# A change to a kernel

A Trainium2 kernel in Tile. Each change is traced through the code before it is run; then its result is given, and at the end why.

## The reference

~~~python
import math
import jax, jax.numpy as jnp
from jax import lax
import numpy as np
D_MODEL = 1024
BATCH = 1
SEQ = 1024
DEPTH = 1
CHUNK = 64
D_MIX = D_MODEL
SB_HEADS = 8
SB_HEAD_DIM = 64
D_SB = SB_HEADS * SB_HEAD_DIM
CONV_GROUPS = 8
D_CONV = D_MIX - D_SB
CONV_WIDTH = 3
D_FF = 2816
Q_BLOCK = 128
EPS = 1e-6
D_IN = 3 * D_SB + 3 * D_CONV
kernel_name = "hybrid_stickbreaking_shortconv_macaron"
def rmsnorm(x, g):
    xf = x.astype(jnp.float32)
    y = xf * lax.rsqrt(jnp.mean(xf * xf, axis=-1, keepdims=True) + EPS)
    return (y * g.astype(jnp.float32)).astype(x.dtype)
def swiglu(h, w_gate, w_up, w_down):
    return (jax.nn.silu(h @ w_gate) * (h @ w_up)) @ w_down
def stick_breaking_attention(q, k, v):
    b, h, s, d = q.shape
    n_blk = s // Q_BLOCK
    scale = 1.0 / math.sqrt(d)
    kf = k.astype(jnp.float32)
    vf = v.astype(jnp.float32)
    key_pos = jnp.arange(s)
    q_blocks = q.reshape(b, h, n_blk, Q_BLOCK, d).transpose(2, 0, 1, 3, 4)
    def one_block(args):
        q_blk, blk = args
        z = jnp.einsum('bhqd,bhkd->bhqk', q_blk.astype(jnp.float32), kf) * scale
        q_pos = blk * Q_BLOCK + jnp.arange(Q_BLOCK)
        strict = key_pos[None, :] < q_pos[:, None]
        log_beta = jax.nn.log_sigmoid(z)
        log_keep = jnp.where(strict, log_beta - z, 0.0)
        later = lax.cumsum(log_keep, axis=3, reverse=True) - log_keep
        a = jnp.where(strict, jnp.exp(log_beta + later), 0.0)
        return jnp.einsum('bhqk,bhkd->bhqd', a, vf)
    out = lax.map(one_block, (q_blocks, jnp.arange(n_blk)))
    return out.transpose(1, 2, 0, 3, 4).reshape(b, h, s, d).astype(q.dtype)
def short_conv_mixer(gate_b, gate_c, u, conv_w, conv_b):
    s = u.shape[1]
    xc = gate_c * u
    pad = jnp.pad(xc, ((0, 0), (CONV_WIDTH - 1, 0), (0, 0)))
    y = conv_b
    for i in range(CONV_WIDTH):
        y = y + pad[:, i:i + s, :] * conv_w[i]
    return gate_b * y
def hybrid_mixer(h, w_in, conv_w, conv_b, sb_out_norm, conv_out_norm, w_out):
    b, s, _ = h.shape
    proj = h @ w_in
    q, k, v, gate_b, gate_c, u = jnp.split(
        proj, [D_SB, 2 * D_SB, 3 * D_SB, 3 * D_SB + D_CONV, 3 * D_SB + 2 * D_CONV], axis=-1)
    def heads(t):
        return t.reshape(b, s, SB_HEADS, SB_HEAD_DIM).transpose(0, 2, 1, 3)
    y_sb = stick_breaking_attention(heads(q), heads(k), heads(v))
    y_sb = y_sb.transpose(0, 2, 1, 3).reshape(b, s, D_SB)
    y_conv = short_conv_mixer(gate_b, gate_c, u, conv_w, conv_b)
    y = jnp.concatenate([rmsnorm(y_sb, sb_out_norm), rmsnorm(y_conv, conv_out_norm)], axis=-1)
    return y @ w_out
def setup_inputs(seed: int = 0) -> dict:
    key = jax.random.key(seed)
    ks = jax.random.split(key, 20)
    def w(k, shape, fan_in):
        return jax.random.normal(k, shape, jnp.float32) * fan_in ** -0.5
    def gain(k, shape):
        return 1.0 + 0.02 * jax.random.normal(k, shape, jnp.float32)
    return {
        "x": jax.random.normal(ks[0], (BATCH, SEQ, D_MODEL), jnp.float32),
        "ffn1_norm": gain(ks[1], (DEPTH, D_MODEL)),
        "ffn1_w_gate": w(ks[2], (DEPTH, D_MODEL, D_FF), D_MODEL),
        "ffn1_w_up": w(ks[3], (DEPTH, D_MODEL, D_FF), D_MODEL),
        "ffn1_w_down": w(ks[4], (DEPTH, D_FF, D_MODEL), D_FF),
        "mix_norm": gain(ks[5], (DEPTH, D_MODEL)),
        "w_in": w(ks[6], (DEPTH, D_MODEL, D_IN), D_MODEL),
        "conv_w": w(ks[7], (DEPTH, CONV_WIDTH, D_CONV), CONV_WIDTH),
        "conv_b": 0.01 * jax.random.normal(ks[8], (DEPTH, D_CONV), jnp.float32),
        "sb_out_norm": gain(ks[9], (DEPTH, D_SB)),
        "conv_out_norm": gain(ks[10], (DEPTH, D_CONV)),
        "w_out": w(ks[11], (DEPTH, D_MIX, D_MODEL), D_MIX),
        "ffn2_norm": gain(ks[12], (DEPTH, D_MODEL)),
        "ffn2_w_gate": w(ks[13], (DEPTH, D_MODEL, D_FF), D_MODEL),
        "ffn2_w_up": w(ks[14], (DEPTH, D_MODEL, D_FF), D_MODEL),
        "ffn2_w_down": w(ks[15], (DEPTH, D_FF, D_MODEL), D_FF),
        "final_norm": gain(ks[16], (D_MODEL,)),
    }
def reference(x, ffn1_norm, ffn1_w_gate, ffn1_w_up, ffn1_w_down, mix_norm, w_in, conv_w, conv_b,
              sb_out_norm, conv_out_norm, w_out, ffn2_norm, ffn2_w_gate, ffn2_w_up, ffn2_w_down,
              final_norm):
    for l in range(DEPTH):
        x = x + 0.5 * swiglu(rmsnorm(x, ffn1_norm[l]), ffn1_w_gate[l], ffn1_w_up[l], ffn1_w_down[l])
        x = x + hybrid_mixer(rmsnorm(x, mix_norm[l]), w_in[l], conv_w[l], conv_b[l],
                             sb_out_norm[l], conv_out_norm[l], w_out[l])
        x = x + 0.5 * swiglu(rmsnorm(x, ffn2_norm[l]), ffn2_w_gate[l], ffn2_w_up[l], ffn2_w_down[l])
    return rmsnorm(x, final_norm)
_drawn_inputs = setup_inputs
def setup_inputs(seed=0):
    import zlib
    import numpy as np
    out = dict(_drawn_inputs(seed))
    spreads = {}
    factors = {'ffn1_norm': 5.002,
     'conv_b': 8.0,
     'sb_out_norm': 5.739,
     'conv_out_norm': 5.721,
     'ffn2_norm': 8.0,
     'final_norm': 2.855}
    for name, (base, spread) in spreads.items():
        noise = np.random.default_rng([zlib.crc32(name.encode()), seed]).standard_normal(out[name].shape)
        drawn = base * np.exp(spread * noise) if base else spread * noise
        out[name] = __import__('jax').numpy.asarray(drawn.astype(out[name].dtype))
    for name, factor in factors.items():
        out[name] = (out[name] * factor).astype(out[name].dtype)
    return out
~~~

## The kernel

This version passes the check below. Parts that the changes do not touch are left out, as marked.

~~~python
import heapq
import math
from contextlib import ExitStack
import concourse.bass as bass
import concourse.tile as tile
from concourse import mybir
from concourse.masks import make_identity
from concourse._compat import with_exitstack
F32 = mybir.dt.float32
F32R = mybir.dt.float32r
AF = mybir.ActivationFunctionType
ALU = mybir.AluOpType
PSUM = bass.MemoryType.PSUM
DRAM = bass.MemoryType.DRAM
P = 128
S = 1024
D = 1024
DFF = 2816
HEADS = 8
HD = 64
DSB = HEADS * HD
DCONV = 512
HALF = 512
EPS = 1e-6
NEG = -1.0e30
EXP_CAP = 2.0**43
STAGES = ((0, 0), (1, 0), (10, 4), (3, 1), (6, 2), (8, 3), (7, 2), (4, 1), (2, 0), (11, 5), (9, 3), (5, 1))
FILL = (0.769, 0.666, 0.641, 0.799)
FIRST, AHEAD = 16, 3
STRETCH = 3
@with_exitstack
def hybrid_block(ctx: ExitStack, tc: tile.TileContext, t: dict):
    nc = tc.nc
    NK = D // P
    NF = DFF // P
    const = ctx.enter_context(tc.tile_pool(name="const", bufs=1))
    sb = ctx.enter_context(tc.tile_pool(name="sb", bufs=1))
    ps = ctx.enter_context(tc.tile_pool(name="ps", bufs=1, space=PSUM))
    dr = ctx.enter_context(tc.tile_pool(name="dr", bufs=1, space=DRAM))
    uid = [0]
    def nm(s):
        uid[0] += 1
        return f"{s}_{uid[0]}"
    def s(dt=F32):
        return sb.tile([P, HALF], dt, name=nm("s"), tag="s", bufs=72)
    def w4(dt=F32R):
        return sb.tile([P, S], dt, name=nm("w"), tag="w", bufs=10)
    def bank():
        return ps.tile([P, HALF], F32, name=nm("ps"), tag="ps", bufs=8)
    def small(shape=(P, 4), dt=F32):
        return sb.tile(list(shape), dt, name=nm("sm"), tag="sm", bufs=16)
    pending, clock, seq = [], [0], [0]
    def after(n, fn, *args):
        seq[0] += 1
        heapq.heappush(pending, (clock[0] + n, seq[0], fn, args))
    def next_event():
        _, _, fn, args = heapq.heappop(pending)
        fn(*args)
    def need(have, key):
        while key not in have:
            next_event()
        return have[key]
    def mm(out, lhs, rhs, **kw):
        nc.tensor.matmul(out, lhs, rhs, **kw)
        clock[0] += 1
        while pending and pending[0][0] <= clock[0]:
            next_event()
    last_silu, last_scaled = [None], [None]
    def behind(inst, earlier):
        tc.add_manual_dep(inst.ins, earlier.ins.name,
                          mybir.DependencyInfo(mybir.DependencyClass.NoSync, mybir.DependencyReason.DATA),
                          reason="order of the queue")
    def f(ap):
        return ap.bitcast(F32)
    def exact(name, fill):
        raw = s()[:, :P]
        fill(raw)
        out = const.tile([P, P], F32R, name=name)
        return out, nc.vector.tensor_copy(out, raw)
    ones_r, _ = exact("ones_r", lambda a: nc.vector.memset(a, 1.0))
    ident_r, ident_done = exact("ident_r", lambda a: make_identity(nc, a))
    ident, ones = f(ident_r), f(ones_r)
    mhalf = const.tile([P, 4], F32, name="mhalf")
    nc.vector.memset(mhalf, -0.5)
    def tri(name, fill_ge, fill_lt):
        raw = s()[:, :P]
        nc.gpsimd.memset(raw, fill_ge)
        nc.gpsimd.affine_select(
            out=raw, in_=raw, compare_op=ALU.is_ge, fill=fill_lt, base=0,
            pattern=[[-1, P]], channel_multiplier=1,
        )
        out = const.tile([P, P], F32R, name=name)
        nc.vector.tensor_copy(out, raw)
        return out
# ... lines 95 to 97 left out
    for name, n in rows:
        part = int(name != "ffn1_norm")
        gcol[name] = part, g0.get(part, 0)
        g0[part] = g0.get(part, 0) + n
    def gains_in(part):
        raw = s()[: g0[part], :P]
        for name, n in rows:
            src = t[name]
            src = src.rearrange("l i (k p) -> (l i k) p", p=P) if name == "conv_w" else src.rearrange(
                "l (k p) -> (l k) p", p=P)
            if gcol[name][0] == part:
                at = gcol[name][1]
                nc.sync.dma_start(out=raw[at : at + n, :], in_=src)
        return raw
    def gains_turn(part, raw):
        n = g0[part]
        gains[part] = const.tile([P, n], F32, name=f"gains{part}")
        gp = bank()
        nc.tensor.transpose(out=gp[:, :n], in_=raw, identity=ident[:n, :n])
        inst = nc.vector.tensor_copy(gains[part], gp[:, :n])
        behind(inst, ident_done)
        return inst
    def gain(name, k):
        part, c = gcol[name]
        return gains[part][:, c + k : c + k + 1]
    def split(hi, lo, x):
        nc.scalar.copy(hi, x)
        nc.vector.tensor_tensor(out=lo, in0=x, in1=f(hi), op=ALU.subtract)
        return hi, lo
    def scaled_split(hi, lo, x, scale):
        last_scaled[0] = nc.scalar.activation(hi, x, AF.Identity, scale=scale)
        nc.vector.scalar_tensor_tensor(out=lo, in0=x, scalar=scale, in1=f(hi), op0=ALU.mult, op1=ALU.subtract)
        return hi, lo
    class Loads:
        def __init__(self):
            self.specs, self.raw = None, []
        def load(self):
            spec = next(self.specs, None)
            if spec is None:
                return
            raw = sb.tile([P, 2 * S], F32, name=nm("raw"), tag="raw", bufs=2)
            for c0, n, view, src in spec:
                nc.sync.dma_start(out=view(raw[:, c0 : c0 + n]), in_=src)
            self.raw.append((raw, max(c0 + n for c0, n, _, _ in spec)))
        def take(self):
            return self.raw.pop(0)
    L = Loads()
    class Stream:
        def __init__(self):
            self.left, self.ready = 0, []
        def prepare(self):
            if self.ready or not self.left:
                return
            self.left -= 1
            raw = L.take()[0][:, :S]
            self.ready.append(split(w4(), w4(), raw))
            L.load()
        def __call__(self, ahead=6):
            self.prepare()
            if ahead is not None:
                after(ahead, self.prepare)
            return self.ready.pop(0)
    W = Stream()
    def mm3(out, lhs, rhs, start, stop, **kw):
        mm(out, lhs[0], rhs[0], start=start, stop=False, **kw)
        yield
        mm(out, lhs[0], rhs[1], start=False, stop=False, **kw)
        yield
        mm(out, lhs[1], rhs[0], start=False, stop=stop, **kw)
        yield
    def wk(w, k):
        return (w[0][:, k * P : (k + 1) * P], w[1][:, k * P : (k + 1) * P])
# ... lines 170 to 182 left out
    def run(gen):
        for _ in gen:
            pass
    def hs(hf):
        return slice(hf * HALF, (hf + 1) * HALF)
    class Rms:
        def __init__(self, ntiles, stretch=1):
            self.stretch = stretch
            self.n, self.left, self.acc, self.res, self.then = ntiles * P, ntiles, None, {}, None
        def add(self, x):
            if self.acc is None:
                self.acc = s()
                nc.scalar.activation(self.acc, x, AF.Square)
            else:
                sq = s()
                nc.scalar.activation(sq, x, AF.Square)
                nc.vector.tensor_tensor(out=self.acc, in0=self.acc, in1=sq, op=ALU.add)
            self.left -= 1
            if not self.left:
                after(10 * self.stretch, self.sums)
        def sums(self):
            st = bank()
            for j in range(4):
                nc.tensor.matmul(st[:, j : j + 1], self.acc[:, j * P : (j + 1) * P], ones[:, 0:1],
                                 start=True, stop=True)
            after(4 * self.stretch, self.columns, st)
        def columns(self, st):
            col = self.res["col"] = rsqrt_mean(st[:, 0:4], 4, self.n)
            after(8 * self.stretch, self.diagonals, col)
        def diagonals(self, col):
# ... lines 213 to 219 left out
            nc.vector.tensor_copy(ch, col)
            nc.vector.tensor_tensor(out=cl, in0=col, in1=f(ch), op=ALU.subtract)
            dh, dl = s(F32R), s(F32R)
            for j in range(4):
# ... lines 224 to 226 left out
            after(8 * self.stretch, self.broadcast, dh, dl)
        def broadcast(self, dh, dl=None):
            o = bank()
            if dl is None:
                nc.tensor.matmul(o, ones, dh, start=True, stop=True)
            else:
                nc.tensor.matmul(o, ones_r, dh, start=True, stop=False)
                nc.tensor.matmul(o, ones_r, dl, start=False, stop=True)
            after(4 * self.stretch, self.rows, o)
        def rows(self, o):
            row = s()
            nc.scalar.copy(row, o)
            self.res["row"] = row
            if self.then:
                self.then(row)
    def rsqrt_mean(sums, n, nfeat):
        v = small()[:, :n]
        nc.vector.tensor_scalar(out=v, in0=sums, scalar1=1.0 / nfeat, scalar2=EPS, op0=ALU.mult, op1=ALU.add)
        r = small()[:, :n]
        nc.gpsimd.tensor_tensor(out=r, in0=v, in1=mhalf[:, :n], op=ALU.pow)
        return r
    def normed(x, g, rms, hi, lo):
        y = s()
        nc.vector.scalar_tensor_tensor(out=y, in0=x, scalar=g, in1=rms, op0=ALU.mult, op1=ALU.mult)
        return split(hi, lo, y)
    class Norm:
        def __init__(self, gname):
            self.gname, self.a, self.x = gname, {}, {}
            self.st = [Rms(NK), Rms(NK)]
        def feed(self, k, hf, src, x, delay=10):
            self.x[k, hf] = x
            self.a[k, hf] = scaled_split(s(F32R), s(F32R), src, gain(self.gname, k))
            after(delay, self.st[hf].add, x)
        def __call__(self, k, hf):
            return self.a[k, hf]
        def col(self, hf):
            return need(self.st[hf].res, "col")
        def row(self, hf):
            return need(self.st[hf].res, "row")
        def rescale(self, k, hf):
            normed(self.x.pop((k, hf)), gain(self.gname, k), self.row(hf), *self.a[k, hf])
    x_tiles = {}
    def xT(d, hf):
        if (d, hf) not in x_tiles:
            x_tiles[d, hf] = s()
        return x_tiles[d, hf]
    w_in, w_out = t["w_in"][0], t["w_out"][0]
    QCOL, KCOL, VCOL, BCOL, CCOL, UCOL = (i * DSB for i in range(6))
    NQ = NF // 2
    FACTORS = ("P2", "P1", "P3", "P6", "P7", "P5", "Q4")
    c_sp = [dr.tile([7, NQ, P, HALF], F32, name=f"c_sp{i}") for i in range(2)]
    UPTO = (2, 3, 3, 3, 5, 6, 6, 6, 8, 9, 9, 9) + (NQ,) * 4
    MADE = (21, 22, 25, 35, 42, 43, 46, 56, 63, 64, 67) + (7 * NQ,) * 5
    TURNS = [(i % 4, UPTO[i - 4] if i > 3 else 0, n) for i, n in enumerate(UPTO)]
    def part(c0, src, **kw):
        n = src.shape[0] // P
        c = src.shape[1]
        return c0, n * c, (lambda a: a.rearrange("p (k c) -> p k c", c=c)), src.rearrange("(k p) c -> p k c", p=P)
    def ffn_weights(i, pre, nstd):
        wg, wu, wd = (t[f"{pre}_w_{n}"][0] for n in ("gate", "up", "down"))
        for m in range(int(i == 0), nstd):
            for w in (wg, wu):
                yield [part(0, w[:, m * P : (m + 1) * P])]
        for m in range(nstd, NF):
            yield [part(j * S, w[:, m * P : (m + 1) * P]) for j, w in enumerate((wg, wu))]
        for j, (g, q0, q1) in enumerate(TURNS):
            if i:
                continue
            n = (q1 - q0) * P
            rows = wd[2 * q0 * P : 2 * q1 * P].rearrange("(k two p) c -> two p k c", two=2, p=P)
            yield [(b * n, n, (lambda a: a.rearrange("p (k c) -> p k c", c=P)),
                    rows[two, :, :, d * P : (d + 1) * P])
                   for b, (two, d) in enumerate(((1, g), (0, g), (1, g + 4), (0, g + 4)))]
        for q in range(NQ * i):
            yield [part(0, wd[2 * q * P : 2 * (q + 1) * P])]
    def mixer_weights():
        def columns(c0):
            return [part(0, w_in[:, c0 : c0 + P])]
        def pairs(p):
            for c0 in (QCOL, KCOL):
                yield columns(c0 + p * P)
        def gates(i):
            for c0 in (CCOL, UCOL):
                yield columns(c0 + i * P)
        for _ in range(2):
            for k in VORDER:
                yield [part(j * DSB, w_in[kk * P : (kk + 1) * P, VCOL : VCOL + DSB]) for j, kk in enumerate(k)]
        yield from pairs(0)
        for i in range(2):
            yield from gates(i)
            yield columns(BCOL + i * P)
            yield from pairs(i + 1)
        yield from gates(2)
        yield from pairs(3)
        yield from gates(3)
        for i in (2, 3):
            yield columns(BCOL + i * P)
        for k0 in (4, 4, 0):
            for c in range(4):
                yield [part(0, w_out[k0 * P : (k0 + 4) * P, c * 2 * P : (c + 1) * 2 * P])]
    VORDER = ((0, 4), (1, 5), (2, 6), (3, 7))
    STD = (3, 3)
    N_MIXER = 8 + 8 + 12 + 12
    def all_weights():
        yield from ffn_weights(0, "ffn1", STD[0])
        yield from mixer_weights()
        yield from ffn_weights(1, "ffn2", STD[1])
    L.specs = all_weights()
    def gated(g, act):
        o = [s(), s()]
        for hf in range(2):
            rms = act.row(hf)
            nc.vector.tensor_tensor(out=o[hf], in0=rms, in1=g[hf], op=ALU.mult)
            nc.scalar.activation(o[hf], o[hf], AF.Silu)
            nc.vector.tensor_tensor(out=o[hf], in0=o[hf], in1=rms, op=ALU.mult)
        return o
    def left(raw, n=HALF, late="P7"):
        a = {}
        def blk(i, m=1):
            return raw[:, i * n : (i + m) * n]
        def pair(dt=F32R):
            return w4(dt)[:, : 2 * n]
        def halves(hi, lo, *names):
            for i, name in enumerate(names):
                a[name] = (hi[:, i * n : (i + 1) * n], lo[:, i * n : (i + 1) * n])
        def two(ap):
            return ap.rearrange("p (n c) -> p n c", c=n)
        yield a
        halves(*split(pair(), pair(), blk(0, 2)), "P2", "P1")
        yield
        y = pair(F32)
        nc.vector.tensor_tensor(out=two(y), in0=two(blk(1, 2)), in1=blk(3).unsqueeze(1).to_broadcast([P, 2, n]),
                                op=ALU.add)
        nc.vector.tensor_tensor(out=blk(3), in0=y[:, :n], in1=blk(2), op=ALU.add)
        nc.vector.tensor_tensor(out=blk(0), in0=blk(3), in1=blk(0), op=ALU.add)
        yield
        def wide():
            hi, lo = pair(), pair()
            split(two(hi), two(lo), two(raw[:, : 4 * n])[:, 0::3])
            halves(hi, lo, "P3", "P6")
        def narrow():
            halves(*split(pair(), pair(), y), "P7", "P5")
        for step in (wide, narrow) if late == "P7" else (narrow, wide):
            step()
            yield
        a["Q4"] = split(s(F32R)[:, :n], s(F32R)[:, :n], blk(2))
        L.load()
        yield
    def left_back(g, q0, q1):
        a = {}
        n = (q1 - q0) * P
        def load(to, i):
            nc.sync.dma_start(out=to.rearrange("p (k c) -> p k c", c=P),
                              in_=c_sp[1][i, q0:q1, :, g * P : (g + 1) * P].rearrange("k p c -> p k c"))
        def begin(i):
            raw = w4(F32)[:, : 2 * n]
            for j in range(2):
                load(raw[:, j * n : (j + 1) * n], i + j)
            return raw
        yield a
        raw = begin(0)
        yield
        for i, after_it in ((0, 4), (4, 2), (2, 6)):
            now = raw
            if after_it < 6:
                raw = begin(after_it)
            else:
                raw = s()[:, :n]
                load(raw, 6)
            parts = split(w4()[:, : 2 * n], w4()[:, : 2 * n], now)
            for j in range(2):
                a[FACTORS[i + j]] = tuple(x[:, j * n : (j + 1) * n] for x in parts)
            yield
        a["Q4"] = split(s(F32R)[:, :n], s(F32R)[:, :n], raw)
        yield
    def right(x, y):
        b = {}
        yield b
        def parts(name, tiles):
            b[name] = [split(s(F32R), s(F32R), a) for a in tiles]
        def comb(out, i, j, op):
            nc.vector.tensor_tensor(out=out, in0=i, in1=j, op=op)
            return out
        def four(k0, hf):
            return [y(k0 + i, hf) for i in range(4)]
        b11 = four(4, 0)
        parts("P1", b11)
        yield
        b21 = four(0, 0)
        parts("P2", b21)
        yield
        b22, b12 = four(0, 1), four(4, 1)
        yield
        t3 = [comb(s(), b22[i], b12[i], ALU.subtract) for i in range(4)]
        parts("P7", t3)
        yield
        t1 = [comb(b11[i], b11[i], b12[i], ALU.subtract) for i in range(4)]
        parts("P5", t1)
        yield
        t2 = [comb(b12[i], t1[i], b22[i], ALU.add) for i in range(4)]
        parts("P6", t2)
        yield
        parts("Q4", [comb(b21[i], t2[i], b21[i], ALU.subtract) for i in range(4)])
        yield
        parts("P3", b22)
        yield
    BANK = {"P1": 0, "P2": 0, "P6": 1, "P7": 2, "Q4": 2, "P5": 3, "P3": 3}
    FEW, ALL = ("P1", "P6", "P2", "P7", "P5", "Q4", "P3"), ("P1", "P2", "P7", "P5", "P6", "Q4", "P3")
    class Blocks:
        def __init__(self, a, b, n):
            self.a, self.b, self.n, self.o, self.done = a, b, n, {}, set()
        def product(self, name):
            i = BANK[name]
            first = i not in self.o
            if first:
                self.o[i] = bank()
            o = self.o[i]
            for k in range(self.n):
                run(mm3(o, wk(self.a[name], k), self.b(name, k), first and k == 0,
                        k == self.n - 1 and name in ("P2", "P6", "Q4", "P3"), skip_group_check=True))
            self.done.add(name)
            return o
        def complete(self, name, *names):
            return name in names and set(names) <= self.done
    class Unit(Blocks):
        def __init__(self, a, b, out):
            super().__init__(a, lambda name, k: b[name][k], 4)
            self.out = out
        def do(self, name):
            o = self.product(name)
            if name == "P1":
                self.p1 = s()
                nc.scalar.copy(self.p1, o)
            if name == "P2":
                self.s0 = s()
                last_silu[0] = nc.scalar.activation(self.s0, o, AF.Silu)
            if name == "P6":
                self.u2 = self.p1
                nc.vector.tensor_tensor(out=self.u2, in0=self.p1, in1=o, op=ALU.subtract)
            if self.complete(name, "P6", "P7"):
                self.u3 = s()
                nc.vector.tensor_tensor(out=self.u3, in0=self.u2, in1=self.o[2], op=ALU.add)
            if self.complete(name, "P6", "P7", "P5"):
                nc.vector.tensor_tensor(out=self.u3, in0=self.u3, in1=self.o[3], op=ALU.add)
            if name == "Q4":
                u = s()
                nc.vector.tensor_tensor(out=u, in0=self.u2, in1=o, op=ALU.add)
                self.store(0, u, self.s0)
            if name == "P3":
                nc.vector.tensor_tensor(out=self.u2, in0=self.u2, in1=o, op=ALU.add)
                last_silu[0] = nc.scalar.activation(self.u2, self.u2, AF.Silu)
                self.store(1, self.u3, self.u2)
        def store(self, hf, u, g):
            nc.vector.scalar_tensor_tensor(out=u, in0=u, scalar=-0.5, in1=g, op0=ALU.mult, op1=ALU.mult)
            self.out(hf, u)
    class Aside:
        def __init__(self, i):
            self.sp, self.op = c_sp[i], ALU.add if i else ALU.subtract
            self.names = (("P1", "P5", "P2", "P3", "P7", "P6", "Q4"), ("P1", "P7", "P2", "Q4", "P5", "P6", "P3"))[i]
            self.raw = 0, 2, 3, (1 if i else None)
            self.even = {}
        def put(self, j, i, x):
            nc.gpsimd.dma_start(out=self.sp[FACTORS.index(self.names[i]), j], in_=x)
        def comb(self, out, x, y, op):
            nc.vector.tensor_tensor(out=out, in0=x, in1=y, op=op)
            return out
        def take(self, m, hf, x):
            j, odd = divmod(m, 2)
            if not odd:
                if not hf:
                    self.e0 = x
                    self.put(j, 0, x)
                else:
                    self.e1 = x
                    self.t1 = self.comb(s(), self.e0, x, self.op)
                    self.put(j, 1, self.t1)
            elif not hf:
                self.o0 = x
                self.put(j, 2, x)
            else:
                self.put(j, 3, x)
                t2 = self.comb(s(), self.t1, x, ALU.add)
                self.put(j, 5, t2)
                t3 = self.comb(self.e1, x, self.e1, self.op)
                self.put(j, 4, t3)
                t4 = self.comb(s(), t2, self.o0, self.op)
                self.put(j, 6, t4)
        def __call__(self, m):
            return lambda hf, x: self.take(m, hf, x)
    def gate_up(i, act, started, nstd):
        out = Aside(i)
        def hidden(m, o, u):
            for hf in range(2):
                nc.vector.scalar_tensor_tensor(out=o[hf], in0=o[hf], scalar=0.5, in1=u[hf], op0=ALU.mult,
                                               op1=ALU.mult)
                out.take(m, hf, o[hf])
        def normed_in_place(k, hf):
            x = act.x[k, hf]
            nc.vector.scalar_tensor_tensor(out=x, in0=x, scalar=gain(act.gname, k), in1=act.row(hf),
                                           op0=ALU.mult, op1=ALU.mult)
            return x
        rights = right(act.x, normed_in_place)
        b = next(rights)
        for m in range(nstd):
            if m == 0 and started:
                continue
            ahead = m == nstd - 1
            g, u = [bank(), bank()], [bank(), bank()]
            run(both(g, W(), NK, act))
            if m == 1 and started:
                hidden(0, gated(started[0], act), started[1])
            o = gated(g, act)
            if ahead:
                next(rights)
            run(both(u, W(), NK, act))
            hidden(m, o, u)
            if ahead:
                next(rights)
                next(rights)
        preps = [left(L.take()[0]) for _ in range(2)]
        units = [Unit(next(p), b, out(nstd + j)) for j, p in enumerate(preps)]
        for p in preps:
            next(p)
        for name in ALL:
            if name not in b:
                next(rights)
            for p in preps:
                next(p, None)
            for u in units:
                u.do(name)
        act.x.clear()
        x_tiles.clear()
        prep = left(L.take()[0])
        a = next(prep)
        run(prep)
        for m in range(nstd + 2, NF):
            unit = Unit(a, b, out(m))
            if m + 1 < NF:
                prep = left(L.take()[0])
                a = next(prep)
            else:
                prep = iter(())
                makers[i] = Prep(i)
                makers[i].begin(0)
            for n, name in enumerate(FEW):
                unit.do(name)
                next(prep, None)
                if i in makers:
                    makers[i].step()
                    makers[i].upto(UPTO[0] * (n + 1))
            run(prep)
        makers[i].end()
    ring, lefts = {}, {}
    ORDER = ("P1", "P7", "P5", "P6", "P2", "Q4", "P3")
    def rights_back(ahead=4):
        todo = [(q, name) for q in range(NQ) for name in ORDER]
        raws = []
        def load():
            q, name = todo[len(raws)]
            raws.append(s())
            nc.sync.dma_start(out=raws[-1], in_=c_sp[0][FACTORS.index(name), q])
        for i, (q, name) in enumerate(todo):
            while len(raws) < min(len(todo), i + ahead):
                load()
            ring.setdefault(q, {})[name] = split(s(F32R), s(F32R), raws[i])
            yield
    def rights_rows():
        def done(name, x):
            b[name] = split(s(F32R), s(F32R), x)
        def comb(out, x, y, op):
            nc.vector.tensor_tensor(out=out, in0=x, in1=y, op=op)
            return out
        for q in range(NQ):
            b = ring[q] = {}
            raw, _ = L.take()
            b11, b12, b21, b22 = (raw[:, i * HALF : (i + 1) * HALF] for i in range(4))
            done("P1", b11)
            comb(b11, b11, b12, ALU.subtract)
            yield
            done("P7", comb(b12, b22, b12, ALU.subtract))
            yield
            done("P5", b11)
            yield
            done("P6", comb(b11, b11, b22, ALU.add))
            yield
            done("P2", b21)
            comb(b21, b11, b21, ALU.subtract)
            yield
            done("Q4", b21)
            yield
            done("P3", b22)
            L.load()
            yield
    class Prep:
        def __init__(self, i):
            self.i, self.made, self.lefts = i, 0, iter(())
            self.rights = rights_rows() if i else rights_back()
        def upto(self, n):
            while self.made < n:
                next(self.rights)
                self.made += 1
        def begin(self, j):
            if j < len(TURNS):
                g, q0, q1 = TURNS[j]
                self.lefts = left_back(g, q0, q1) if self.i else left(L.take()[0], (q1 - q0) * P, "P3")
                lefts[j] = next(self.lefts)
        def step(self):
            next(self.lefts, None)
        def end(self):
            run(self.lefts)
    makers = {}
    class Turn(Blocks):
        kept = {}
        def __init__(self, j, acc, tiles):
            self.g, q0, q1 = TURNS[j]
            super().__init__(lefts[j], lambda name, k: ring[q0 + k][name], q1 - q0)
            self.first, self.last = q0 == 0, q1 == NQ
            self.acc, self.tiles = acc, tiles
        def add(self, i, hf, x):
            nc.gpsimd.dma_start(out=self.acc(self.g + 4 * i, hf), in_=x, accum_op=ALU.add)
        def do(self, name, ready):
            o = self.product(name)
            if name == "P1":
                if self.first:
                    self.kept[self.g] = s()
                    nc.scalar.copy(self.kept[self.g], o)
                else:
                    u = self.kept[self.g]
                    nc.vector.tensor_tensor(out=u, in0=u, in1=o, op=ALU.add)
            if name == "P6":
                u = self.kept[self.g]
                nc.vector.tensor_tensor(out=u, in0=u, in1=o, op=ALU.subtract)
            if self.last:
                self.end(name, o, ready)
                return
            if name == "P2":
                x = s()
                nc.scalar.copy(x, o)
                self.add(0, 0, x)
            if name == "P7":
                self.p7 = s()
                nc.scalar.activation(self.p7, o, AF.Copy, scale=-1.0)
            if name == "P5":
                nc.vector.tensor_tensor(out=self.p7, in0=self.p7, in1=o, op=ALU.subtract)
                self.add(1, 1, self.p7)
            if name == "Q4":
                x = s()
                nc.scalar.activation(x, o, AF.Copy, scale=-1.0)
                self.add(1, 0, x)
            if name == "P3":
                x = s()
                nc.scalar.copy(x, o)
                self.add(0, 1, x)
        def end(self, name, o, ready):
            x = lambda i, hf: self.tiles(self.g + 4 * i, hf)
            def comb(t, y, op):
                nc.vector.tensor_tensor(out=t, in0=t, in1=y, op=op)
            if name == "P6":
                u = self.kept.pop(self.g)
                comb(x(1, 1), u, ALU.subtract)
                ready(self.g + 4, 1)
                comb(x(1, 0), u, ALU.subtract)
                comb(x(0, 1), u, ALU.add)
            if name == "P2":
                comb(x(0, 0), o, ALU.add)
                ready(self.g, 0)
            if name in ("P7", "P5"):
                comb(x(1, 1), o, ALU.subtract)
            if name == "Q4":
                comb(x(1, 0), o, ALU.subtract)
                ready(self.g + 4, 0)
            if name == "P3":
                comb(x(0, 1), o, ALU.add)
                ready(self.g, 1)
    def down(i, acc, tiles, back, ready):
        prep = makers.pop(i)
        for j in range(len(TURNS)):
            k = j + 1
            prep.begin(k)
            if len(TURNS) - 4 <= k < len(TURNS):
                for hf in range(2):
                    back(k % 4, hf)
                    back(k % 4 + 4, hf)
            turn = Turn(j, acc, tiles)
            made = MADE[j - 1] if j else 7 * UPTO[0]
            for n, name in enumerate(ORDER):
                turn.do(name, ready)
                prep.step()
                prep.upto(made + (MADE[j] - made) * (n + 1) // 7)
            prep.end()
        ring.clear()
        lefts.clear()
    x_in = t["x"][0]
    x_sp = [dr.tile([NK, P, S], F32, name=f"x_sp{i}") for i in range(2)]
    act0 = Norm("ffn1_norm")
    xr = {}
    def rows_in(hf, c):
        for j in range(2):
            xr[hf, c, j] = s().rearrange("p (j c) -> p j c", j=2)
            nc.sync.dma_start(out=xr[hf, c, j], in_=x_in[hf * HALF + j * 2 * P : hf * HALF + (j + 1) * 2 * P,
                                                         c * 2 * P : (c + 1) * 2 * P].rearrange("(j p) c -> p j c", p=P))
    def turn(k, hf):
        tp = bank()
        for j in range(4):
            last = nc.tensor.transpose(out=tp[:, j * P : (j + 1) * P],
                                       in_=xr[hf, k // 2, j // 2][:, j % 2, (k % 2) * P : (k % 2 + 1) * P],
                                       identity=ident)
        x = xT(k, hf)
        act0.feed(k, hf, tp, x, 45 if hf else 50)
        (nc.scalar.copy if k % 2 else nc.vector.tensor_copy)(x, tp)
        nc.gpsimd.dma_start(out=x_sp[0][k][:, hs(hf)], in_=x)
        return last
    w0 = [(t[f"ffn1_w_{n}"][0][:, :P], w4(F32), w4(), w4()) for n in ("gate", "up")]
    def w0_in(part):
        for src, raw, _, _ in w0:
            nc.sync.dma_start(out=raw[:, hs(part)].rearrange("p (k c) -> p k c", c=P),
                              in_=src[hs(part)].rearrange("(k p) c -> p k c", p=P))
    def w0_split(i, part):
        _, raw, hi, lo = w0[i]
        inst = nc.scalar.copy(hi[:, hs(part)], raw[:, hs(part)])
        if part:
            behind(inst, last_scaled[0])
        behind(nc.vector.tensor_tensor(out=lo[:, hs(part)], in0=raw[:, hs(part)], in1=f(hi)[:, hs(part)],
                                       op=ALU.subtract), first_done[0])
    first = gains_in(0)
    rows_in(0, 0)
# ... lines 753 to 755 left out
    for hf, c in ((0, 2), (0, 3), (1, 0), (1, 1), (1, 2), (1, 3)):
        rows_in(hf, c)
    L.load()
    L.load()
    others = gains_in(1)
    idle = bank()
    def warm(n, earlier=None):
        for _ in range(n):
            inst = nc.tensor.matmul(idle[:, :P], ones, ones, start=True, stop=True)
            if earlier is not None:
                behind(inst, earlier)
    warm(7)
# ... lines 768 to 774 left out
    warm(2, turn(*turns.pop(0)))
    W.left = 2 * (STD[0] - 1)
    for k in range(NK):
        for o, w in ((g[0], wg), (u[0], wu)):
# ... lines 779 to 791 left out
    def x_back(d, hf):
        nc.sync.dma_start(out=xT(d, hf), in_=x_sp[0][d][:, hs(hf)])
    def to_mixer(d, hf):
        x = xT(d, hf)
        if hf:
            later.append((d, hf, x, x))
        else:
            act1.feed(d, hf, x, x)
        nc.gpsimd.dma_start(out=x_sp[1][d][:, hs(hf)], in_=x)
    later = []
    down(0, lambda d, hf: x_sp[0][d][:, hs(hf)], xT, x_back, to_mixer)
    table_set = nc.scalar.preload_act_table_set("natural_log_exp_and_others")
    behind(table_set, last_silu[0])
# ... lines 805 to 808 left out
    W.left = N_MIXER + 2 * STD[1]
    for hf in range(2):
# ... lines 811 to 834 left out
    y_sp = dr.tile([8, P, S], F32, name="y_sp")
    qk = {}
    def proj(w, hf, o):
        o.append(bank())
        for k in range(NK):
            yield from mm3(o[-1], wk(w, k), act1(k, hf), k == 0, k == NK - 1)
# ... lines 841 to 844 left out
        for hf in range(2):
# ... lines 846 to 856 left out
        for hf in range(2):
# ... lines 858 to 866 left out
    r_sp = dr.tile([NK, P, S], F32, name="r_sp")
    def to_rows(hf, i):
        for j in range(4):
            tp = bank()
            for q in range(4):
                nc.tensor.transpose(out=tp[:, q * P : (q + 1) * P], in_=xT(4 * i + q, hf)[:, j * P : (j + 1) * P],
                                    identity=ident)
            r = s()
            nc.scalar.copy(r, tp)
            nc.gpsimd.dma_start(out=r_sp[4 * hf + j][:, hs(i)], in_=r)
# ... lines 877 to 885 left out
        def scaled(i, rms):
            out = (s(F32R), s(F32R))
            g = gain("conv_out_norm" if k0 else "sb_out_norm", i)
            nc.vector.scalar_tensor_tensor(out=y[i], in0=y[i], scalar=g, in1=rms, op0=ALU.mult, op1=ALU.mult)
            yn[k0 + i, hf] = split(*out, y[i])
        def then(rms):
            for i in range(4):
                after(4 * i * STRETCH, scaled, i, rms)
        st.then = then
        return st
    def x_load(hf):
        for d in range(NK):
            nc.sync.dma_start(out=xT(d, hf), in_=x_sp[1][d][:, hs(hf)])
# ... lines 899 to 916 left out
    def conv_in(i):
# ... lines 918 to 920 left out
        for hf in range(2):
# ... lines 922 to 926 left out
        for hf in range(2):
            o = []
            yield from proj(w, hf, o)
            xc.append(sb.tile([P, HALF + 2], F32, name=nm("xc"), tag="xc", bufs=2))
# ... lines 931 to 939 left out
    def conv_out(w, i, hf):
        o = []
        yield from proj(w, hf, o)
        y = conv_y[i][hf]
        nc.vector.tensor_tensor(out=y, in0=y, in1=o[0], op=ALU.mult)
        if i < 2:
            nc.sync.dma_start(out=y_sp[4 + i][:, hs(hf)], in_=y)
    def conv(i):
        yield from conv_in(i)
        w = W()
        for hf in range(2):
            yield from conv_out(w, i, hf)
# ... lines 952 to 954 left out
        for hf in range(2):
# ... lines 956 to 966 left out
    def last_norm():
        last_y.append(group_norm(0, 1, {3: last_y[0]}))
    last_y = [None]
    def unit(head, hf, b, prev, y):
# ... lines 971 to 977 left out
        def mmu(out, lhs, rhs, start=False, stop=False):
            mm(out, lhs, rhs, start=start, stop=stop, skip_group_check=True)
        def scores():
            kst, qh, ql = qk[head]
            z = u["z"] = bank()
            kb = kst[b // 4][:, b % 4 * P : (b % 4 + 1) * P]
            mmu(z[:, cols], kb, qh[hf][:, cols], start=True)
            if diag:
                mmu(z[:, c0:c1], ident_r, negm)
            mmu(z[:, cols], kb, ql[hf][:, cols], stop=True)
        def exp_z():
            u["s"] = s()
            behind(nc.scalar.activation(u["s"][:, cols], u["z"][:, cols], AF.Exp), table_set)
        def cap():
            sc = u["s"][:, cols]
            nc.vector.tensor_scalar(out=sc, in0=sc, scalar1=EXP_CAP, scalar2=None, op0=ALU.min)
        def log():
            sc = u["s"][:, cols]
            nc.scalar.activation(sc, sc, AF.Ln, bias=1.0)
        def softplus():
            sc = u["s"][:, cols]
            nc.vector.tensor_tensor(out=sc, in0=sc, in1=u["z"][:, cols], op=ALU.max)
        def add_later():
            if prev is not None:
                sc = u["s"][:, c1:]
                nc.vector.tensor_tensor(out=sc, in0=sc, in1=prev["s"][:, c1:], op=ALU.add)
        def sum_hi():
            u["sh"] = s(F32R)
            nc.scalar.copy(u["sh"][:, cols], u["s"][:, cols])
        def sum_lo():
            u["sl"] = s(F32R)
            nc.vector.tensor_tensor(out=u["sl"][:, cols], in0=u["s"][:, cols], in1=f(u["sh"])[:, cols],
                                    op=ALU.subtract)
        def minus_sum():
            z = u["z"]
            if prev is not None:
                mmu(z[:, c1:], ntric, prev["sh"][:, c1:])
                mmu(z[:, c1:], ntric, prev["sl"][:, c1:])
            mmu(z[:, cols], ntri, u["sh"][:, cols])
            mmu(z[:, cols], ntri, u["sl"][:, cols], stop=True)
        def weights():
            u["ah"] = s(F32R)
            nc.scalar.activation(u["ah"][:, cols], u["z"][:, cols], AF.Exp)
            nc.scalar.activation(u["z"][:, cols], u["z"][:, cols], AF.Exp)
        def weights_lo():
            u["al"] = s(F32R)
            nc.vector.tensor_tensor(out=u["al"][:, cols], in0=u["z"][:, cols], in1=f(u["ah"])[:, cols],
                                    op=ALU.subtract)
# ... lines 1026 to 1048 left out
        for head, hf in ((2 * p, 0), (2 * p, 1), (2 * p + 1, 0), (2 * p + 1, 1)) if p < 3 else (
                (6, 0), (7, 0), (6, 1), (7, 1)):
# ... lines 1051 to 1058 left out
    done = 0
    def pump(n):
        nonlocal done
        while n > 0 and done < len(fill):
            if next(fill[done], fill) is fill:
                done += 1
            else:
                n -= 1
# ... lines 1067 to 1094 left out
    def rows_back(tt, hf):
        rows[tt, hf] = s()
        nc.sync.dma_start(out=rows[tt, hf], in_=r_sp[tt][:, hs(hf)])
# ... lines 1098 to 1117 left out
        for hf in range(2):
# ... lines 1119 to 1125 left out
_INS = ["x", "ffn1_norm", "ffn1_w_gate", "ffn1_w_up", "ffn1_w_down", "mix_norm", "w_in", "conv_w", "conv_b",
        "sb_out_norm", "conv_out_norm", "w_out", "ffn2_norm", "ffn2_w_gate", "ffn2_w_up", "ffn2_w_down",
        "final_norm"]
def kernel(**inputs):
# ... lines 1130 to 1136 left out
    for name in _INS:
        a = _np.ascontiguousarray(inputs[name])
        arrays[f"in_{name}"] = a
        t[name] = nc.dram_tensor(f"in_{name}", a.shape, _mybir.dt.from_np(a.dtype), kind="ExternalInput").ap()
    t["out"] = nc.dram_tensor("out_y", (1, S, D), _mybir.dt.float32, kind="ExternalOutput").ap()
# ... lines 1142 to 1146 left out
~~~

## The check

Each version is built for the chip and then run in the instruction-level simulator with its race detector on. The run must end, and the outputs must be finite and agree with the reference within bounds. A version can fail by a data race, a semaphore race, a deadlock, NaN or inf, wrong values, a read of memory that it has not written, or a refusal by the build. The simulator fills memory that was never written with NaN and refuses most reads of bytes that still belong to an earlier tile. Tile gives a tile its slot at its first write; tiles of one tag take their slots in the order in which the code first writes them, while other ready work may be reordered; a deadlock over slots is found when the kernel is built.

## Change 1, to the kernel above

~~~diff
--- before.py
+++ after.py
@@ -275,6 +275,7 @@
     NQ = NF // 2
     FACTORS = ("P2", "P1", "P3", "P6", "P7", "P5", "Q4")
     c_sp = [dr.tile([7, NQ, P, HALF], F32, name=f"c_sp{i}") for i in range(2)]
+    l_sp = dr.tile([4, 4, P, NQ, P], F32, name="l_sp")
     UPTO = (2, 3, 3, 3, 5, 6, 6, 6, 8, 9, 9, 9) + (NQ,) * 4
     MADE = (21, 22, 25, 35, 42, 43, 46, 56, 63, 64, 67) + (7 * NQ,) * 5
     TURNS = [(i % 4, UPTO[i - 4] if i > 3 else 0, n) for i, n in enumerate(UPTO)]
@@ -290,15 +291,15 @@
         for m in range(nstd, NF):
             yield [part(j * S, w[:, m * P : (m + 1) * P]) for j, w in enumerate((wg, wu))]
         for j, (g, q0, q1) in enumerate(TURNS):
+            n = (q1 - q0) * P
             if i:
+                yield [(b * n, n, (lambda a: a.rearrange("p (k c) -> p k c", c=P)), l_sp[b, g, :, q0:q1, :])
+                       for b in range(4)]
                 continue
-            n = (q1 - q0) * P
             rows = wd[2 * q0 * P : 2 * q1 * P].rearrange("(k two p) c -> two p k c", two=2, p=P)
             yield [(b * n, n, (lambda a: a.rearrange("p (k c) -> p k c", c=P)),
                     rows[two, :, :, d * P : (d + 1) * P])
                    for b, (two, d) in enumerate(((1, g), (0, g), (1, g + 4), (0, g + 4)))]
-        for q in range(NQ * i):
-            yield [part(0, wd[2 * q * P : 2 * (q + 1) * P])]
     def mixer_weights():
         def columns(c0):
             return [part(0, w_in[:, c0 : c0 + P])]
@@ -372,33 +373,6 @@
         a["Q4"] = split(s(F32R)[:, :n], s(F32R)[:, :n], blk(2))
         L.load()
         yield
-    def left_back(g, q0, q1):
-        a = {}
-        n = (q1 - q0) * P
-        def load(to, i):
-            nc.sync.dma_start(out=to.rearrange("p (k c) -> p k c", c=P),
-                              in_=c_sp[1][i, q0:q1, :, g * P : (g + 1) * P].rearrange("k p c -> p k c"))
-        def begin(i):
-            raw = w4(F32)[:, : 2 * n]
-            for j in range(2):
-                load(raw[:, j * n : (j + 1) * n], i + j)
-            return raw
-        yield a
-        raw = begin(0)
-        yield
-        for i, after_it in ((0, 4), (4, 2), (2, 6)):
-            now = raw
-            if after_it < 6:
-                raw = begin(after_it)
-            else:
-                raw = s()[:, :n]
-                load(raw, 6)
-            parts = split(w4()[:, : 2 * n], w4()[:, : 2 * n], now)
-            for j in range(2):
-                a[FACTORS[i + j]] = tuple(x[:, j * n : (j + 1) * n] for x in parts)
-            yield
-        a["Q4"] = split(s(F32R)[:, :n], s(F32R)[:, :n], raw)
-        yield
     def right(x, y):
         b = {}
         yield b
@@ -479,26 +453,47 @@
         def store(self, hf, u, g):
             nc.vector.scalar_tensor_tensor(out=u, in0=u, scalar=-0.5, in1=g, op0=ALU.mult, op1=ALU.mult)
             self.out(hf, u)
+    wd2 = t["ffn2_w_down"][0]
     class Aside:
         def __init__(self, i):
-            self.sp, self.op = c_sp[i], ALU.add if i else ALU.subtract
-            self.names = (("P1", "P5", "P2", "P3", "P7", "P6", "Q4"), ("P1", "P7", "P2", "Q4", "P5", "P6", "P3"))[i]
-            self.raw = 0, 2, 3, (1 if i else None)
-            self.even = {}
+            self.part = i
+            self.names = ("P1", "P5", "P2", "P3", "P7", "P6", "Q4")
         def put(self, j, i, x):
-            nc.gpsimd.dma_start(out=self.sp[FACTORS.index(self.names[i]), j], in_=x)
+            nc.gpsimd.dma_start(out=c_sp[self.part][FACTORS.index(self.names[i]), j], in_=x)
         def comb(self, out, x, y, op):
             nc.vector.tensor_tensor(out=out, in0=x, in1=y, op=op)
             return out
+        def weights(self, j):
+            if not self.part or j >= NQ:
+                return
+            self.w = [s() for _ in range(4)]
+            for i in range(4):
+                nc.sync.dma_start(out=self.w[i], in_=wd2[(2 * j + i // 2) * P : (2 * j + i // 2 + 1) * P, hs(i % 2)])
+        def differences(self, j):
+            if not self.part or j >= NQ:
+                return
+            b11, b12, b21, b22 = self.w
+            t1 = self.comb(b11, b11, b12, ALU.subtract)
+            self.put(j, 1, t1)
+            t3 = self.comb(b12, b22, b12, ALU.subtract)
+            self.put(j, 4, t3)
+            t2 = self.comb(b22, t1, b22, ALU.add)
+            self.put(j, 5, t2)
+            t4 = self.comb(b21, t2, b21, ALU.subtract)
+            self.put(j, 6, t4)
         def take(self, m, hf, x):
             j, odd = divmod(m, 2)
+            if self.part:
+                nc.gpsimd.dma_start(out=l_sp[2 * hf + 1 - odd, :, :, j, :].rearrange("g p c -> p g c"),
+                                    in_=x.rearrange("p (g c) -> p g c", c=P))
+                return
             if not odd:
                 if not hf:
                     self.e0 = x
                     self.put(j, 0, x)
                 else:
                     self.e1 = x
-                    self.t1 = self.comb(s(), self.e0, x, self.op)
+                    self.t1 = self.comb(s(), self.e0, x, ALU.subtract)
                     self.put(j, 1, self.t1)
             elif not hf:
                 self.o0 = x
@@ -507,9 +502,9 @@
                 self.put(j, 3, x)
                 t2 = self.comb(s(), self.t1, x, ALU.add)
                 self.put(j, 5, t2)
-                t3 = self.comb(self.e1, x, self.e1, self.op)
+                t3 = self.comb(self.e1, x, self.e1, ALU.subtract)
                 self.put(j, 4, t3)
-                t4 = self.comb(s(), t2, self.o0, self.op)
+                t4 = self.comb(s(), t2, self.o0, ALU.subtract)
                 self.put(j, 6, t4)
         def __call__(self, m):
             return lambda hf, x: self.take(m, hf, x)
@@ -568,9 +563,15 @@
                 prep = iter(())
                 makers[i] = Prep(i)
                 makers[i].begin(0)
+            pair = (m - nstd - 2) * NQ // (NF - nstd - 4)
+            odd = pair == (m - nstd - 1) * NQ // (NF - nstd - 4)
             for n, name in enumerate(FEW):
                 unit.do(name)
                 next(prep, None)
+                if n == 0 and not odd:
+                    out.weights(pair)
+                if n == 5 and not odd:
+                    out.differences(pair)
                 if i in makers:
                     makers[i].step()
                     makers[i].upto(UPTO[0] * (n + 1))
@@ -578,49 +579,26 @@
         makers[i].end()
     ring, lefts = {}, {}
     ORDER = ("P1", "P7", "P5", "P6", "P2", "Q4", "P3")
-    def rights_back(ahead=4):
+    def rights_back(part, ahead=4):
         todo = [(q, name) for q in range(NQ) for name in ORDER]
         raws = []
         def load():
             q, name = todo[len(raws)]
             raws.append(s())
-            nc.sync.dma_start(out=raws[-1], in_=c_sp[0][FACTORS.index(name), q])
+            src = c_sp[part][FACTORS.index(name), q]
+            if part and name in ("P1", "P2", "P3"):
+                m = 2 * q + int(name != "P1")
+                src = wd2[m * P : (m + 1) * P, hs(int(name == "P3"))]
+            nc.sync.dma_start(out=raws[-1], in_=src)
         for i, (q, name) in enumerate(todo):
             while len(raws) < min(len(todo), i + ahead):
                 load()
             ring.setdefault(q, {})[name] = split(s(F32R), s(F32R), raws[i])
             yield
-    def rights_rows():
-        def done(name, x):
-            b[name] = split(s(F32R), s(F32R), x)
-        def comb(out, x, y, op):
-            nc.vector.tensor_tensor(out=out, in0=x, in1=y, op=op)
-            return out
-        for q in range(NQ):
-            b = ring[q] = {}
-            raw, _ = L.take()
-            b11, b12, b21, b22 = (raw[:, i * HALF : (i + 1) * HALF] for i in range(4))
-            done("P1", b11)
-            comb(b11, b11, b12, ALU.subtract)
-            yield
-            done("P7", comb(b12, b22, b12, ALU.subtract))
-            yield
-            done("P5", b11)
-            yield
-            done("P6", comb(b11, b11, b22, ALU.add))
-            yield
-            done("P2", b21)
-            comb(b21, b11, b21, ALU.subtract)
-            yield
-            done("Q4", b21)
-            yield
-            done("P3", b22)
-            L.load()
-            yield
     class Prep:
         def __init__(self, i):
             self.i, self.made, self.lefts = i, 0, iter(())
-            self.rights = rights_rows() if i else rights_back()
+            self.rights = rights_back(i)
         def upto(self, n):
             while self.made < n:
                 next(self.rights)
@@ -628,7 +606,7 @@
         def begin(self, j):
             if j < len(TURNS):
                 g, q0, q1 = TURNS[j]
-                self.lefts = left_back(g, q0, q1) if self.i else left(L.take()[0], (q1 - q0) * P, "P3")
+                self.lefts = left(L.take()[0], (q1 - q0) * P, "P3")
                 lefts[j] = next(self.lefts)
         def step(self):
             next(self.lefts, None)
~~~

### Trace

1. The diff, in order.
   - A new DRAM tile `l_sp` of `[4, 4, P, NQ, P]`, 4·4·128·11·128·4 bytes, about 11.5 MB.
   - `ffn_weights`: for i=1 the 16 turn specs now read `l_sp`, and the 11 row specs of `wd` go.
   - `left_back` goes, with its tag `w` and `s` tiles.
   - `Aside`: for part 1, `weights` and `differences` put weight combinations into `c_sp[1]`, and `take` stores the raw hidden tile into `l_sp`.
   - `gate_up`: a schedule of pairs in the unit loop.
   - `rights_back(part)` serves both parts and reads `wd2` for P1, P2, P3; `rights_rows` goes.
   - `Prep` uses `left` and `rights_back` for both.

2. Is `l_sp` laid out as its reader expects? The write is `l_sp[2 * hf + 1 - odd, :, :, j, :]`, permuted to p g c, from `x` [128, 512] seen as p (g c): both [128, 4, 128]. So b=0 is (odd, hf 0), b=1 (even, hf 0), b=2 (odd, hf 1), b=3 (even, hf 1). For i=0 the list is `((1, g), (0, g), (1, g + 4), (0, g + 4))`, the same order with hf 1 as output tile g+4. The read `l_sp[b, g, :, q0:q1, :]` is [128, k, 128], and the view of `raw[:, b*n : b*n+n]` is too. The largest turn has n=384, so 4n=1536 of 2048 columns, all four blocks written.

3. Do the left factors keep their values? Call the blocks e0, e1, o0, o1. The old `Aside(1)` stored P1=e0, P7=e0+e1, P2=o0, Q4=o1, P5=e1+o1, P6=e0+e1+o1, P3=P6+o0. In `left`, blk1=e0 is P1 and blk0=o0 is P2. Then y is (blk1+blk3, blk2+blk3) = (e0+e1, o1+e1), P7 and P5. Next blk3=y0+o1 is P6, blk0=blk3+o0 is P3, and blk2=o1 is Q4. All seven agree.

4. Do the right factors? The old `rights_rows` gave P1=b11, P5=b11-b12, P7=b22-b12, P6=P5+b22, P2=b21, Q4=P6-b21, P3=b22. `self.w[i]` takes row block 2j+i//2 and column half i%2, so b11, b12, b21, b22 in order. `differences` puts index 1 (P5)=b11-b12, index 4 (P7)=b22-b12, index 5 (P6)=t1+b22, index 6 (Q4)=t2-b21. In place, b12 is read for t1 before t3 overwrites it, and b22 is read for t3 before t2 overwrites it. `put` of t1 reads b11, which nobody overwrites later. P1 is read from row 2q, half 0; P2 from 2q+1, half 0; P3 from 2q+1, half 1. These match.

5. Is every part of `c_sp[1]` that is read written first? With nstd=3, m runs 5..21 and the divisor is 15: pair=(m-5)·11//15, skipped when the next m gives the same.
   - m=5: 0 and 0, skipped. m=6: 0 then 1, pair 0. m=7: pair 1. m=8: skipped.
   - m=9, 10, 11: pairs 2, 3, 4. m=12 skipped. m=13, 14, 15: 5, 6, 7. m=16 skipped.
   - m=17, 18, 19: 8, 9, 10. m=20: 11 and 11, skipped. m=21: 11 then 12, and `j >= NQ` returns.

   All eleven pairs are put by m=19, and `differences` at n=5 always follows `weights` at n=0 of the same m. `rights_back(1)` starts at m=21. It reads only P7, P5, P6, Q4 there, exactly indices 4, 1, 5, 6. The P1, P2, P3 planes of `c_sp[1]` stay unwritten, but the branch on `name in ("P1", "P2", "P3")` replaces their source.

6. Could a prefetch read `l_sp` before it is written? Two raw tiles are outstanding, so finishing `left` of spec k loads spec k+2. The `left` of m=20 ends inside the iteration m=19 and loads turn 0, q 0:2, hidden 0..3. The `left` of m=21 ends at m=20 and loads turn 1, q 0:3, hidden 0..5. Turn 0's `left` ends in iteration 21 and loads turn 2, again 0:3. Turn 3 and later are loaded in `down`, after hidden 21 has been stored. Every read follows its writers in code order, and Tile orders the DRAM accesses of a tracked tile. The DMA page's warning that two DMAs on a queue are unordered is met by those waits.

7. Does the take count hold? At turn 0 the list holds turns 0 and 1; each `left` ends with one `L.load()`. Sixteen takes meet sixteen specs; after the last, `next(self.specs, None)` gives None and `load` returns. The removed `L.load()` in `rights_rows` belonged to the removed specs.

8. Can tag `s`, 72 slots, deadlock? In the unit loop the seven rights hold 7·4·2=56. Around n=5 add Q4 pairs of this and the next unit (4), u2, u3, s0, u (4) and the four weight tiles: 68. The old held t1, e1, o0, t2, t4 go in part 1. At m=21 no weight tiles are taken, and the mix of rights leaving while `rights_back` makes 2(n+1) factors is that of i=0. In turns, the four raws ahead are also those of i=0. The i=1 consumers of `down` sit in lines left out, so their exact count cannot be formed; i=0 additionally keeps pairs for `act1.feed` there.

9. Tag `w`, ten slots: `left` takes seven per turn (two, y, two, two), as i=0 does with the same `"P3"` order. That order gives P7 and P5 before P6 and P3, agreeing with `ORDER`.

10. Operands: `weights` issues plain SP DMAs of [128, 512]; `put` and `take` issue plain POOL DMAs with no cast. The `tensor_tensor` calls have two SBUF inputs starting at partition 0, so the VectorE page's quadrant hazard has nothing to act on. No PSUM operand is new. A row of 128 floats is 512 B, far under the descriptor limit.

11. Names: `wd2` is bound before `Aside` is used, and `rights_back` closes over it. `pair` and `odd` in `gate_up` are locals that collide with nothing printed; `part` as a parameter hides the function only inside `rights_back`. `FACTORS` and `Turn` are untouched, so signs and banks stay.

12. Weighing: the riskiest new access is the early load of turns 0 to 2 from `l_sp` while units still write it, closed by `UPTO` of 2, 3, 3 against hidden tiles written long before. The remaining doubt is slot pressure on `s` in the second `down`, partly hidden. The forecast is that the version ends with correct values.

Verdict before the run: it passes the check (chance of passing: 86 in 100).

### Result

The version passed the check. It also gave the right result on a Trainium2 chip.

## Why change 1 passed

A near version produced NaN or inf:

~~~text
NonfiniteError: c_sp1_80 has 65536 nan elements, 100%
~~~

From that version to this one:

~~~diff
--- before.py
+++ after.py
@@ -564,5 +564,6 @@
                 makers[i] = Prep(i)
                 makers[i].begin(0)
-            pair, odd = divmod(m - nstd - 2, 2)
+            pair = (m - nstd - 2) * NQ // (NF - nstd - 4)
+            odd = pair == (m - nstd - 1) * NQ // (NF - nstd - 4)
             for n, name in enumerate(FEW):
                 unit.do(name)
~~~

`c_sp[1]` must hold the P5, P7, P6 and Q4 planes of all `NQ` = 11 pairs before `rights_back(1)` loads them. Only `differences(pair)` in the unit loop writes them.

That loop runs `range(nstd + 2, NF)`, m = 5 to 21. The near version's `divmod(m - nstd - 2, 2)` divides 0 to 16 by two, so the nine even values give pairs 0 to 8. Pairs 9 and 10 were never written, because `m` starts after the `nstd + 2` = 5 tiles made before the loop.

The message shows a `c_sp1` read of 65536 elements, 100% NaN. That is 128·512, one whole plane. The message names no pair; likely it is P7 of pair 9, the first such plane that `ORDER` reaches.

The passing line `pair = (m - nstd - 2) * NQ // (NF - nstd - 4)` spreads the eleven pairs over 15 steps, and `odd` skips a step whose successor has the same pair. Pairs 0 to 10 fall at m = 6, 7, 9, 10, 11, 13, 14, 15, 17, 18, 19, before `makers[i] = Prep(i)` at m = 21. P1, P2 and P3 come from `wd2`.

The deciding rule, that every DRAM plane read must first be written, comes from the message and the checker's NaN fill.

The trace in hindsight. Step 5 decided it: it ran the schedule over m = 5 to 21, and the recount gives the same pairs and the same skipped steps (5, 8, 12, 16, 20). It also matched indices 4, 1, 5 and 6 to the planes that are read; the near version writes those same planes, but not for pairs 9 and 10. Step 12 named the early `l_sp` loads as the riskiest access, while the near run shows the pair schedule to be the tighter place. Step 8 could form no total for the second `down`, whose consumers are in left-out lines; the result settles that the slots of tag `s` suffice in the build.

To carry over. When work is moved into a loop over another index, run the index map at both ends and check that every item that a later read names is produced before that read, especially where the loop has fewer trips than twice the item count.
